# A change to a kernel

A Trainium2 kernel in raw Bass. Each change is traced through the code before it is run; then its result is given, and at the end why.

## The inputs

From the reference program:

~~~python
D_MODEL = 1024
BATCH = 1
SEQ = 1024
DEPTH = 1
D_MIX = D_MODEL
D_CONV = D_MIX // 2
CONV_GROUPS = 8
D_GLA = D_MIX - D_CONV
GLA_HEADS = 4
HEAD_V = D_GLA // GLA_HEADS
HEAD_K = HEAD_V // 2
D_GLA_K = GLA_HEADS * HEAD_K
GATE_RANK = 16
GATE_NORMALIZER = 16.0
CHUNK = 64
D_FF = 2816
CONV_WIDTH = 3
EPS = 1e-6
SPLIT_SIZES = (D_CONV, D_CONV, D_CONV,
               D_GLA_K, D_GLA_K, D_GLA, D_GLA,
               GATE_RANK, GATE_RANK)
D_IN = sum(SPLIT_SIZES)
N_MIXERS = 2
RMS_EPS = 1e-6
MLA_HEADS = 8
QK_NOPE_DIM = 128
QK_ROPE_DIM = 64
V_HEAD_DIM = 128
Q_LORA_RANK = 384
KV_LORA_RANK = 256
ROPE_THETA = 10000.0
Q_BLOCK = 128
MLA_WIDTH = MLA_HEADS * V_HEAD_DIM
MLA_QK_DIM = QK_NOPE_DIM + QK_ROPE_DIM
MLA_IN_WIDTH = Q_LORA_RANK + KV_LORA_RANK + QK_ROPE_DIM + MLA_WIDTH
HYENA_WIDTH = D_MODEL
HYENA_ORDER = 2
SHORT_CONV = 3
POS_EMB_DIM = 33
POS_BANDS = (POS_EMB_DIM - 1) // 2
FILTER_HIDDEN = 64
N_DIRS = 2
DECAY_TARGET = 1e-2
FAST_DECAY_PCT = 0.3
def setup_inputs(seed=0):
    out = dict(first_inputs(seed))
    for name, value in second_inputs(seed + 1).items():
        if name != "x":
            out[name + "_2"] = value
    return out
def setup_inputs(seed=0):
    import zlib
    import numpy as np
    out = dict(_drawn_inputs(seed))
    spreads = {}
    factors = {'gate_bias_fwd': 4.613,
     'gate_bias_bwd': 4.299,
     'l0_norm_2': 8.0,
     'l0_q_norm_2': 8.0,
     'l0_kv_norm_2': 8.0,
     'final_norm_2': 5.9}
    for name, (base, spread) in spreads.items():
        noise = np.random.default_rng([zlib.crc32(name.encode()), seed]).standard_normal(out[name].shape)
        drawn = base * np.exp(spread * noise) if base else spread * noise
        out[name] = jnp.asarray(drawn.astype(out[name].dtype))
    for name, factor in factors.items():
        out[name] = (out[name] * factor).astype(out[name].dtype)
    return out
~~~

## The kernel

This version passes the check below. Parts that the changes do not touch are left out, as marked.

~~~python
from contextlib import ExitStack
import concourse.bass as bass
from concourse import mybir
ACT = mybir.ActivationFunctionType
ALU = mybir.AluOpType
AX = mybir.AxisListType
F32 = mybir.dt.float32
F32R = mybir.dt.float32r
U8 = mybir.dt.uint8
P = 128
T = 1024
HT = 512
# ... lines 13 to 17 left out
HEADS = 4
# ... lines 19 to 25 left out
QT, KVT = QR // P, KVR // P
# ... lines 27 to 50 left out
                 (FT - 1, "P5"), (FT - 1, "P4"), (FT - 1, "P3")]
SW_UNITS = [(q, kind) for q in range(SP, FT) for kind in KINDS]
SW_UNITS.insert(8, SW_UNITS.pop(6))
SW_TAKEN = [(q + back, part) for q in range(SP, FT + 1) for back, part in ((-1, "C22"), (-1, "C12"), (0, "C11"))
            if SP <= q + back < FT]
# ... lines 56 to 62 stand in the diff
PART = (3, 4, 0, 1, 2)
L0_SLOTS = (0, 1, 2, 3, 0, 1, 2, 3, 0, 1, 2, 3, 0, 1)
E_CONV = U_CONV
# ... lines 66 to 72 stand in the diff
C_BIAS = C_HN + 1
C_CA = C_BIAS + HEADS
C_CF = C_CA + 12
NC = C_CF + 6 * FT
LINE_PAD = 88
def block_kernel(nc, xT, w_units, cols, w_gate, cos_t, sin_t, ident_t, mask_t, outT):
    ctx = ExitStack()
    with ctx:
        def sem(name):
            return ctx.enter_context(nc.semaphore(name))
        def sb(name, shape, dt=F32):
            return ctx.enter_context(nc.sbuf_tensor(name, shape, dt))
        def over(*tensors):
            with ExitStack() as s:
                return [s.enter_context(nc.sbuf_tensor(*t)) for t in tensors]
        mix = nc.dram_tensor("mix", (12 * P, T), F32, kind="Internal").ap()
        resid1 = nc.dram_tensor("resid1", (KT, P, T), F32, kind="Internal").ap()
        resid2 = nc.dram_tensor("resid2", (KT, P, T), F32, kind="Internal").ap()
        down_sums = nc.dram_tensor("down_sums", (FT, P, 8, P), F32, kind="Internal").ap()
        acts = nc.dram_tensor("acts", (FT, P, T), F32, kind="Internal").ap()
        gates = nc.dram_tensor("gates", (MH, P, T), F32, kind="Internal").ap()
# ... lines 94 to 100 stand in the diff
        dec = sb("dec", [P, 2, NCH])
        sb("to_line", [P, LINE_PAD])
        wstage = sb("wstage", [P, STG, 8, P])
        wh = sb("wh", [P, RING, 8, P], F32R)
# ... lines 105 to 111 stand in the diff
            ("gc", [P, T], F32), ("qi", [P, T], F32), ("conv", [P, T], F32), ("prod", [P, T], F32))
        yo, = over(("yo", [P, KT, T], F32))
        yoh, = over(("yoh", [P, KT, T], F32R))
        _f, sw3 = over(("pad12", [P, 6, T], F32), ("sw3", [P, 8, P], F32R))
        ch, gspill = over(("ch", [P, CT, T], F32R), ("gspill", [P, 3, T], F32))
        _c, qnh, qnl, qps = over(("pad2", [P, CT, T], F32), ("qnh", [P, 2, HT], F32R),
                                 ("qnl", [P, 2, HT], F32R), ("qps", [P, 2, HT], F32R))
        sb("region1", [P, 8 * T])
        hh, hl = over(("hh", [P, KT, T], F32R), ("hl", [P, KT, T], F32R))
        hhf, hlf = over(("hhf", [P, KT, T], F32), ("hlf", [P, KT, T], F32))
        ybh, ybl = over(("ybh", [P, 4, T], F32R), ("ybl", [P, 4, T], F32R))
        _e, wy = over(("pad9", [P, 8, T], F32), ("wy", [P, 8, 8, P], F32R))
        pth, ptl, vh, vl, pp = over(
            ("pth", [P, TT, HT], F32R), ("ptl", [P, TT, HT], F32R), ("vh", [P, TT, 2 * P], F32R),
            ("vl", [P, TT, 2 * P], F32R), ("pp", [P, 4, T], F32))
        y3, res = over(("y3", [P, KT, T], F32), ("res", [P, KT, T], F32))
        sb("region2", [P, 16 * T])
        yah, yal, cum, m01, lr, wg = over(
            ("yah", [P, 4, T], F32R), ("yal", [P, 4, T], F32R), ("cum", [P, HEADS, T], F32),
            ("m01", [P, T], F32), ("lr", [P, T], F32), ("wg", [P, HEADS, P], F32))
        _l, lrh, _m, lrl, wgl, wgh = over(
            ("pad18", [P, 3, T], F32), ("lrh", [P, T], F32R), ("pad19", [P, 9, T], F32), ("lrl", [P, T], F32R),
            ("wgl", [P, HEADS, P], F32R), ("wgh", [P, HEADS, P], F32R))
        spill, _y, sgo, _z, spv, scf, scb = over(
            ("spill", [P, 3, T], F32), ("pad3", [P, 4, T], F32), ("sgo", [P, T], F32), ("pad4", [P, HEADS, T], F32),
            ("spv", [P, NCH, P], F32), ("scf", [P, HT], F32), ("scb", [P, HT], F32))
        _i, rks, rkw = over(("pad15", [P, 4, T], F32), ("rks", [P, KT, 32], F32), ("rkw", [P, KT, 32], F32))
        _w, xr = over(("pad5", [P, 12, T], F32), ("xr", [P, 2, T], F32))
        uu, t3h, t3l, t4l, t1h, t1l, cc = over(
            ("uu", [P, 2, T], F32), ("t3h", [P, 4, HT], F32R), ("t3l", [P, 4, HT], F32R), ("t4l", [P, 4, HT], F32R),
            ("t1h", [P, 4, HT], F32R), ("t1l", [P, 4, HT], F32R), ("cc", [P, 3, T], F32))
        _g, t3f, t4f, _h, t1f = over(("pad13", [P, 4, T], F32), ("t3f", [P, 4, HT], F32), ("t4f", [P, 4, HT], F32),
                                     ("pad14", [P, 2, T], F32), ("t1f", [P, 4, HT], F32))
        early, = over(("early", [P, 2, 8, P], F32R))
        _j, late = over(("pad16", [P, 8, T], F32), ("late", [P, 8, HT], F32))
        _x, wx = over(("pad8", [P, 8, T], F32), ("wx", [P, 4, 8, P], F32R))
        _k, kw = over(("pad17", [P, 4, T], F32), ("kw", [P, KT, ROPE], F32))
        kph, kpl, cost, sint, cl, cq, acc = over(
            ("kph", [P, T], F32R), ("kpl", [P, T], F32R), ("cost", [P, T], F32), ("sint", [P, T], F32),
            ("cl", [P, CT, T], F32R), ("cq", [P, CT, T], F32), ("acc", [P, T], F32))
        _a, _b, knh, knl, rope, qpb = over(
            ("pad6", [P, 4, T], F32), ("pad7", [P, CT, T], F32), ("knh", [P, 2, T], F32R),
            ("knl", [P, 2, T], F32R), ("rope", [P, 2, HT], F32), ("qpb", [P, 2, HT], F32R))
        sb("region3", [P, 15 * T])
        psum = ctx.enter_context(nc.psum_tensor("psum", [P, 8, HT], F32))
        kot, vv, sc = ko, vt, sq[:, 1, :]
# ... lines 158 to 162 left out
        def slot(n):
            return psum[:, 2 * n:2 * n + 2, :].rearrange("p a b -> p (a b)")
# ... lines 165 to 182 left out
        sums_of = {kind: sq[:, n // 2, n % 2 * HT:n % 2 * HT + HT].rearrange("p (k m) -> p k m", k=4)
                   for n, kind in enumerate(("P5", "P6", "P7", "P3"))}
# ... lines 185 to 304 left out
        def last_out(m, half):
            return bank(7) if m == half == 0 else slot(m % 3)[:, half * HT:half * HT + HT]
# ... lines 307 to 322 left out
        def gate_place(m):
            return gspill[:, m % 3, :] if m < 6 else sq[:, m % 2, :]
# ... lines 325 to 346 left out
        sc_ready, o_done, osq_ready, osum_done = sem("sc_ready"), sem("o_done"), sem("osq_ready"), sem("osum_done")
# ... lines 348 to 354 left out
        w_sum, val_taken, halves_done = sem("w_sum"), sem("val_taken"), sem("halves_done")
        up_evac, tap_sum, act_silu, a_mul = sem("up_evac"), sem("tap_sum"), sem("act_silu"), sem("a_mul")
        act_out = [sem(f"act_out{j}") for j in range(2)]
        a_hi, a_lo, down_done = sem("a_hi"), sem("a_lo"), sem("down_done")
# ... lines 359 to 364 stand in the diff
        y_even, y_odd = sem("y_even"), sem("y_odd")
        rope_in, rope_part, kp_sum, kp_hi, kp_lo = sem("rope_in"), sem("rope_part"), sem("kp_sum"), sem("kp_hi"), sem("kp_lo")
        csq_ready, cacc_step, csum_done, c_root, c_rstd = sem("csq_ready"), sem("cacc_step"), sem("csum_done"), sem("c_root"), sem("c_rstd")
        c_norm, c_hi, c_lo = sem("c_norm"), sem("c_hi"), sem("c_lo")
# ... lines 369 to 390 left out
        OPENING = tuple((at, where, kind, 6 + j % 2) for j, (at, where, kind, _b) in enumerate(PIECES[0]))
# ... lines 392 to 399 left out
        def pieces(pair, par, step, place, last):
            base, found = pair * PAIR + (len(AHEAD) + len(PIECES[0]) * par), []
            order = order_of(pair, par)
            for j, (at, where, kind, bk) in enumerate(order):
# ... lines 404 to 409 left out
        def out_of_6(pair, par, step):
            last = max(j for j, p in enumerate(order_of(pair, par)) if p[0] <= step and p[3] == 6)
            return pair * PAIR + (len(AHEAD) + len(PIECES[0]) * par) + last + 1
        @block.sync
        def _(sync):
# ... lines 415 to 506 left out
            def store_sums(i):
                sync.wait_ge(sums_made, RANKS + 4 * i + 4)
                for upper in range(2):
                    sync.dma_start(down_sums[DK * upper + i], sum_set(i)[upper]).then_inc(sums_out, DMA)
            def load_right(i):
# ... lines 512 to 516 left out
                elif n == 1:
# ... lines 518 to 522 left out
                elif n == 2:
# ... lines 524 to 576 left out
        def _(pool):
            pool.memset(ones[:, :], 1.0)
# ... lines 579 to 587 left out
            def split_one(u):
                high, low = place(u)
                if u not in BY_ACT:
# ... lines 591 to 593 left out
                    pool.tensor_tensor(high, stage(u), ones[:, :].unsqueeze(1).to_broadcast([P, 8, P]),
# ... lines 595 to 598 left out
                pool.tensor_tensor(low, stage(u), high.bitcast(F32), ALU.subtract).then_inc(w_split, 1)
            def key_differences(h):
# ... lines 601 to 605 left out
                for rows, last, signal in ((slice(0, CH), CH - 1, to_first), (slice(CH, P), 0, to_last)):
                    pool.tensor_tensor(ko3[rows], c3[rows, :, last:last + 1].to_broadcast([CH, NCH, CH]),
                                       c3[rows], ALU.subtract).then_inc(signal, 1)
# ... lines 609 to 643 left out
            for h in range(HEADS - 1):
                pool.wait_ge(yb_hi, h + 1)
                pool.tensor_tensor(ybl[:, h, :], cum[:, h, :], ybh[:, h, :].bitcast(F32),
                                   ALU.subtract).then_inc(yb_lo, 1)
# ... lines 648 to 669 left out
        def _(pe):
            SPLIT = ((wh, 0), (wh, 1), (wl, 0))
            def products(out, wslot, b, x, xk, start, stop):
                for n, (w, part) in enumerate(SPLIT):
# ... lines 674 to 682 left out
            def first_units():
                for k in range(KT):
                    pe.wait_ge(h_hi, k + 1)
                    for u in (1, 2):
                        if k == 0:
                            pe.wait_ge(w_split, u)
                        for n, (w, x) in enumerate(((wh, hh), (wl, hh), (wh, hl))):
                            if (u, n) == (1, 2):
                                pe.wait_ge(h_lo, k + 1)
                            for half in range(2):
                                t = slice(half * HT, half * HT + HT)
                                mm = pe.matmul(slot(u)[:, t], w[:, u, k, :], x[:, k, t], start=k == n == 0,
# ... lines 695 to 697 left out
            def ranks(part):
                for half in range(2):
                    t = slice(half * HT, half * HT + HT)
                    for j in range(4):
                        mm = pe.matmul(slot(3)[32 * j:32 * j + 32, t], rkw[:, 4 * part + j, :], xin[:, 4 * part + j, t],
                                       start=part == 0, stop=part == 1)
                return mm
            def half_products(out, parts, k, half, start, stop):
                t = slice(half * HT, half * HT + HT)
                for m, (w, part) in enumerate(((0, 0), (0, 1), (1, 0))):
# ... lines 708 to 710 left out
            def norm_sum_half(n, half, bk):
                t = slice(half * HT, half * HT + HT)
                pe.wait_ge(sq_used, (KT - 1) * (2 * n + half))
                pe.matmul(bank(bk), ones[:, :], root[:, t], start=True, stop=True).then_inc(norm_sum, 1)
            def sums(out, x, start=True, stop=True):
                for half in range(2):
                    t = slice(half * HT, half * HT + HT)
                    mm = pe.matmul(out[:, t], ones[:, :], x[:, t], start=start, stop=stop)
                return mm
            def sum_half(half, n, summed):
                t = slice(half * HT, half * HT + HT)
                pe.wait_ge(acc_step, summed * (KT - 1))
                pe.matmul(bank(n), ones[:, :], root[:, t], start=True, stop=True).then_inc(half_sum, 1)
# ... lines 724 to 729 left out
            sums(slot(0), root[:, :]).then_inc(norm_sum, 1)
            ranks(1).then_inc(unit_done, 1)
            def gate(g):
                pe.wait_ge(*((gate_evac, g) if g else (rank_low, 2)))
                for n, (w, x) in enumerate(((wgh, lrh), (wgh, lrl), (wgl, lrh))):
                    for half in range(2):
                        t = slice(half * HT, half * HT + HT)
                        mm = pe.matmul(slot(3)[:, t], w[:, g, :], x[:, t], start=n == 0, stop=n == 2)
                mm.then_inc(gate_done, 1)
            for u in range(RING, U_CONV):
                pe.wait_ge(w_split, u + 1)
                pe.wait_ge(*((evac, u - 2) if u > RING else (root_ready, 1)))
                unit(slot(u % 3), u % RING, H)
                if u in (3, 5, 7, 9):
                    gate(u // 2 - 1)
            def gla_keys(h):
                pe.wait_ge(kout_ready, h + 1)
                pe.wait_ge(sc_masked, 2 * h + 1)
                for n in range(TT):
                    mm = pe.transpose(slot(2)[:, n * P:(n + 1) * P], ko[:, n * P:(n + 1) * P], idn[:, :])
                mm.then_inc(kt_done, 1)
            def gla_values(h):
                pe.wait_ge(v_in, DMA * (h + 1))
                pe.wait_ge(sc_masked, 2 * h + 2)
                for n in range(TT):
                    mm = pe.transpose(slot(3)[:, n * P:(n + 1) * P], vt[:, n * P:(n + 1) * P], idn[:, :])
# ... lines 756 to 764 left out
            def gla_scores(h, s):
                if s == 0:
                    pe.wait_ge(qi_ready, h + 1)
                    pe.wait_ge(ki_ready, h + 1)
                    pe.wait_ge(*((osq_ready, h) if h else (evac, U_CONV - 1)))
# ... lines 770 to 778 left out
            def gla_output(h):
                pe.wait_ge(sc_ready, 2 * h + 2)
                pe.wait_ge(state_step, 30 * (h + 1))
                for n in range(TT):
                    tok = slice(n * P, (n + 1) * P)
                    pe.matmul(slot(2)[:, tok], vv[:, tok], sc[:, tok], start=n % 4 == 0, stop=False,
                              skip_group_check=True)
                    for c in (2 * n, 2 * n + 1):
                        tok = slice(c * CH, (c + 1) * CH)
                        mm = pe.matmul(slot(2)[:, tok], spv[:, c, :], qi[:, tok], start=False,
# ... lines 789 to 796 stand in the diff
                elif kind == "keys":
                    gla_keys(h)
                elif kind == "values":
                    gla_values(h)
                elif kind == "sums":
# ... lines 802 to 809 stand in the diff
                    if at in GLA_AT:
                        gla_piece(GLA_AT[at], c // 3)
                    if k == 0:
                        pe.wait_ge(w_split, U_CONV + c + 1)
                        pe.wait_ge(evac, E_CONV + c - 1 if c else E_CONV - 2)
                    mm = products(slot((c + 1) % 2), (U_CONV + c) % RING, k, H, k, k == 0, k == KT - 1)
                mm.then_inc(unit_done, 1)
            Y = [((yah, yal), k) for k in range(4)] + [((ybh, ybl), k) for k in range(4)]
            TILE_BANK = [(m + 2) % 8 for m in range(KT)]
            GLA_READ = ((evac, E_OUT - 1), (evac, E_OUT - 1), (osq_ready, HEADS), (osq_ready, HEADS), (oroot, HEADS),
                        (oroot, HEADS), (evac, E_OUT), (evac, E_OUT))
            def out_half(half, m, ks):
                t = slice(half * HT, half * HT + HT)
                high, low = place(U_OUT + half * KT + m)
                if ks[0] == 0:
# ... lines 825 to 828 left out
                for k in ks:
# ... lines 830 to 832 left out
                    for n, (w, x) in enumerate(((high, xh), (high, xl), (low, xh))):
                        mm = pe.matmul(bank(TILE_BANK[m]), w[:, k, :], x[:, xk, t], start=k == 0 and n == 0,
                                       stop=k == KT - 1 and n == 2)
                if ks[-1] == KT - 1:
                    mm.then_inc(unit_done, 1)
# ... lines 838 to 843 stand in the diff
                out_half(0, m, (KT - 1,))
            for m in range(5, KT):
                out_half(0, m, range(KT))
            for m in range(KT):
                out_half(1, m, range(KT))
# ... lines 849 to 889 left out
            def ff_unit(j, count):
                pe.wait_ge(w_split, count + (U_FF + 1))
                pe.wait_ge(up_evac, count - 3)
                unit(slot(j % 4), (j + 2) % RING, H)
# ... lines 894 to 913 left out
            def product(q, kind):
# ... lines 915 to 918 left out
                elif kind == "P2":
                    pe.wait_ge(up_evac, taken_after(q - 2, "C11") if q >= SP + 2 else 2 * q - 3)
                elif kind == "P5":
                    pe.wait_ge(up_evac, taken_after(q - 2, "C12") if q >= SP + 2 else 2 * q - 2)
                elif kind == "P3":
# ... lines 924 to 929 left out
                for k in range(4):
                    if q == SP and k % 2 == 0:
                        pe.wait_ge(sw_lo, made(SW_RIGHT[kind], k // 2))
                    for n, (w, x) in enumerate(((high, xh), (high, xl), (low, xh))):
# ... lines 934 to 938 left out
            def down_free(f, m):
                if f == 0:
                    pe.wait_ge(up_evac, taken_after(FT - 1, "C11"))
                elif f == 1:
                    pe.wait_ge(val_taken, NS)
                    pe.wait_ge(up_evac, taken_after(FT - 1, "C12"))
                elif f < 5:
# ... lines 946 to 950 left out
            def down(s):
# ... lines 952 to 955 left out
                for m in range(4):
                    if p == 0:
                        down_free(f, m)
                    for n, (w, x) in enumerate(((high, ah), (high, al), (low, ah))):
# ... lines 960 to 964 left out
                    elif p == DK - 1:
# ... lines 966 to 985 left out
            def project(out, wslot, b0, tiles, half):
                t = slice(half * HT, half * HT + HT)
                for n, k in enumerate(tiles):
                    for m, (w, x) in enumerate(((wh, ch), (wh, cl), (wl, ch))):
# ... lines 990 to 992 left out
            def piece(number, kind, bk, out_before, pair, par):
# ... lines 994 to 1002 left out
                elif kind[0] == "N":
                    mm = project(bank(bk), ring(u), 0, range(QT), half)
                elif kind[0] == "R":
                    mm = project(bank(bk), ring(u), QT, range(QT), half)
                else:
                    for n in range(2):
                        tok = slice((2 * half + n) * P, (2 * half + n + 1) * P)
                        for k in range(KVT):
                            for m, (x, w) in enumerate(((ch, wh), (cl, wh), (ch, wl))):
# ... lines 1012 to 1015 left out
            for j in range(5, len(L0_SLOTS)):
                if j == len(L0_SLOTS) - 1:
                    pe.wait_ge(evac, E_LAST - 2)
                    pe.wait_ge(c_lo, CT)
                    for number, kind in enumerate(FIRST):
# ... lines 1021 to 1025 left out
                unit(slot(L0_SLOTS[j]), ring(U_L0 + j), H)
                if j in (8, 9):
# ... lines 1028 to 1032 left out
                    sums(slot(3), (c_total, root[:, :])[j - 8]).then_inc(csum_done, 1)
            def scores(pair, par, n):
# ... lines 1035 to 1044 left out
                elif n % 4 == 0:
                    wait(pe, piece_out, pair * PAIR + (len(AHEAD) + len(PIECES[0]) * par + (1 if par else 2) * g))
                    pe.wait_ge(qp_lo, pair * 4 + (2 * g + par + 1))
                for half in range(2):
# ... lines 1049 to 1051 left out
                    for m, (a, b) in enumerate(((qnh, knh[:, par]), (qnh, knl[:, par]), (qnl, knh[:, par]),
                                                ((qps, qpb)[par], kph), ((qps, qpb)[par], kpl))):
                        mm = pe.matmul(slot(n % 2)[:, t], a[:, g, q], b[:, t], start=m == 0, stop=m == 4)
# ... lines 1055 to 1059 left out
            def turn(pair, par, n):
# ... lines 1061 to 1063 left out
                for k in range(TT):
                    if k in (0, TT // 2):
                        wait(pe, pt_lo, before - (k == 0))
                    mm = pe.transpose(slot(2)[:, k * P:(k + 1) * P], pp[:, n % 4, k * P:(k + 1) * P], idn[:, :])
                mm.then_inc(t_done, 1)
            def weigh(pair, par, g, out_before):
# ... lines 1070 to 1073 left out
                for k in range(TT):
                    for m, (w, x) in enumerate(((vh, pth), (vh, ptl), (vl, pth))):
# ... lines 1076 to 1086 left out
            def head_pair(pair, first, last):
                for par in range(2):
                    for n in range(8):
# ... lines 1090 to 1099 left out
                        elif not (first and par == 0):
# ... lines 1101 to 1114 left out
            def first_heads(m, ks):
                pe.wait_ge(w_split, U_LAST + m + 1)
                for k in ks:
                    pe.wait_ge(ol_ready, k + 1)
                    mm = last_products(m, k, (1,) if m == 0 and k < len(FILL_AT) else (0, 1))
                if ks[-1] == KT - 1:
# ... lines 1121 to 1142 left out
            def token_sums(part):
                out, blocks, first = bank(STAT_BANK[part]), PART_BLOCKS[part], PARTS[part].start
                pe.wait_ge(facc_step, KT - 1 + part)
                for n, x in enumerate((root[:, :], sq[:, 1, :])):
                    if n:
                        pe.wait_ge(fsq_ready, 3 * KT + 2 * part)
                    for b in range(blocks):
                        tok = slice(first + b * P, first + b * P + P)
                        mm = pe.matmul(out[:, b:b + 1], x[:, tok], ones[:, 0:1], start=n == b == 0,
# ... lines 1152 to 1159 left out
            for part in range(3):
                t = PARTS[part]
                for m in (KT - 2, KT - 1):
# ... lines 1163 to 1167 left out
                    for k in range(KT):
# ... lines 1169 to 1172 left out
                        for n, (w, high) in enumerate(SPLIT):
# ... lines 1174 to 1179 left out
        def _(act):
# ... lines 1181 to 1183 left out
            def high_and_square(src, gain, k, t, used, meanwhile=None):
                act.activation(hh[:, k, t], src, ACT.Copy, scale=col[:, gain + k:gain + k + 1]).then_inc(h_hi, 1)
# ... lines 1186 to 1189 left out
                act.activation(sq[:, k % 2, t] if k else root[:, t], src, ACT.Square).then_inc(sq_ready, 1)
            def weight_high(u, signal=None, by=1):
# ... lines 1192 to 1194 left out
                act.activation(place(u)[0], stage(u), ACT.Copy).then_inc(signal or w_act, by)
# ... lines 1196 to 1208 left out
            take_root(root[:, :], slot(0), D, 0, root_ready)
            act.wait_ge(const_in, 3 * DMA)
            act.activation(wgh[:, :, :], wg[:, :, :], ACT.Copy).then_inc(rank_high, 1)
            act.wait_ge(evac, 1)
            act.activation(lrh[:, :], lr[:, :], ACT.Copy).then_inc(rank_high, 1)
            def gate_logs(g):
                z = sq[:, g % 2, :]
# ... lines 1216 to 1255 left out
            def centre_tap(j):
                act.wait_ge(prod_ready, j + 1)
                act.activation(conv[:, :], prod[:, :], ACT.Copy,
                               scale=col[:, C_CA + 3 * j + 1:C_CA + 3 * j + 2]).then_inc(conv_mid, 1)
            def conv_high(j):
                act.wait_ge(conv_sum, j * 3 + 3)
                act.activation(yah[:, j, :], conv[:, :], ACT.Copy).then_inc(ya_hi, 1)
            def turned_kv(h):
                act.wait_ge(kt_done, h + 1)
                act.activation(kot[:, :], slot(2), ACT.Copy).then_inc(kot_ready, 1)
                act.wait_ge(vt_done, h + 1)
                act.activation(vv[:, :], slot(3), ACT.Copy).then_inc(vv_ready, 1)
            def head_root(h):
                act.wait_ge(osum_done, h + 1)
                if h:
                    act.wait_ge(o_norm, 3 * h - 1)
                take_root(root[:, :], slot(3), P, 1, oroot)
            def head_output(h):
                act.wait_ge(o_done, h + 1)
                act.activation(cum[:, h, :], slot(2), ACT.Copy)
# ... lines 1276 to 1281 stand in the diff
            for h in range(HEADS):
                if h:
                    head_root(h - 1)
                if h + 1 < HEADS:
                    decay_k(h + 1)
# ... lines 1287 to 1317 left out
            def out_tile(half, m):
                t = slice(half * HT, half * HT + HT)
                act.wait_ge(unit_done, U_OUT + half * KT + m + 1)
                act.activation(yo[:, m, t], bank((m + 2) % 8), ACT.Copy)
                if m >= 3:
                    act.wait_ge(acc_step, half * (KT - 1) + m - 2)
                act.activation(sq[:, m % 2, t] if m else root[:, t], bank((m + 2) % 8), ACT.Square).then_inc(evac, 1)
# ... lines 1325 to 1376 left out
            def ff_centre(p, s, counted):
# ... lines 1378 to 1382 left out
                act.activation((cc[:, 0, :], cc[:, 1 + p % 2, :])[s], uu[:, 1 - s, :], ACT.Copy,
# ... lines 1384 to 1395 left out
            def left_high(s):
# ... lines 1397 to 1399 left out
                act.activation(left_place(s)[0], left_stage(s), ACT.Copy).then_inc(w_act, 1)
            def right_half_high(s):
# ... lines 1402 to 1408 left out
                act.activation(ah[s % DEEP], right_source(s), ACT.Copy).then_inc(a_hi, 1)
# ... lines 1410 to 1412 left out
            def right_high(name, after, *free):
# ... lines 1414 to 1416 left out
                for piece in range(2):
                    k = slice(2 * piece, 2 * piece + 2)
                    act.activation(SW_HIGH[name][:, k, :], SW_FULL[name][:, k, :], ACT.Copy).then_inc(sw_hi, 1)
            def product_high(q, kind):
                u = product_unit(q, kind)
                if kind in sums_of:
                    act.wait_ge(w_sum, RANKS + 4 * (q - SP) + ("P5", "P6", "P7", "P3").index(kind) + 1)
# ... lines 1424 to 1428 left out
                act.activation(place(u)[0], product_source(q, kind), ACT.Copy).then_inc(w_act, 1)
            def snap(q, n):
# ... lines 1431 to 1433 left out
                elif n != 1 and q > SP:
                    act.wait_ge(up_evac, taken_after(q - 1, ("C11", None, "C22")[n]))
                elif n and (q, n) != (SP, 1):
                    act.wait_ge(up_evac, 2 * SP)
                act.activation(snap_place(q, n), bank(4 * (q % 2)), ACT.Copy).then_inc(sw_snap, 1)
            def value_taken(q):
                act.wait_ge(unit_done, product_done(q, "P4"))
                act.wait_ge(tap_sum, (q - 1) * 4 + (4 if q == SP else 2))
                act.activation(uu[:, 0, T0], bank(4 * (q % 2)), ACT.Copy).then_inc(val_taken, 1)
# ... lines 1443 to 1525 left out
            def taken(f, m):
                to = (m, T1) if f == 0 else (4 + m, T0) if f == 1 else (m, T0) if f == 2 else (4 + m, T1)
                phase_done(f, m)
                act.activation(yo[:, to[0], to[1]], bank(down_bank(f, m)), ACT.Copy).then_inc(y_even, 1)
            def squared(half, m):
# ... lines 1531 to 1533 left out
                elif not half:
# ... lines 1535 to 1539 left out
                act.activation(sq[:, m % 2, t] if m else root[:, t], yo[:, m, t], ACT.Square).then_inc(fsq_ready, 1)
# ... lines 1541 to 1592 left out
            for n in range(CT):
# ... lines 1594 to 1596 left out
                act.activation(sq[:, n % 2, :], c_tile(n), ACT.Square).then_inc(csq_ready, 1)
# ... lines 1598 to 1606 left out
            act.activation(kph[:, :], yo[:, 1, :], ACT.Copy).then_inc(kp_hi, 1)
# ... lines 1608 to 1610 left out
            for n in range(2):
                act.wait_ge(csum_done, n + 1)
                take_root((c_total, root[:, :])[n], slot(3), (QR, KVR)[n], 0, c_root)
                weight_high(U_L0 + 11 + n)
                for k in (range(QT), range(QT, CT))[n]:
# ... lines 1616 to 1618 left out
                    act.activation(ch[:, k, :], c_tile(k), ACT.Copy).then_inc(c_hi, 1)
# ... lines 1620 to 1624 left out
            def piece(number, kind, bk, out_before, pair, par):
                if kind[0] == "R":
                    g = int(kind[1])
                    act.wait_ge(qp_sum, pair * 2 + (3 if kind in AHEAD else 2))
                    for q in (qps, qpb):
                        act.activation(q[:, g, :], rope[:, 0, :], ACT.Copy).then_inc(qp_hi, 1)
# ... lines 1631 to 1635 left out
                elif kind[0] == "N":
# ... lines 1637 to 1639 left out
                act.activation(out, bank(bk), ACT.Copy).then_inc(piece_hi, 1)
            def normalise(pair, par, n):
                c = pair * 16 + (8 * par + n)
                act.wait_ge(s_inv, c + 1)
                act.activation(pp[:, n % 4, :], pp[:, n % 4, :], ACT.Copy,
                               scale=stat[:, n % 4, 3:4]).then_inc(p_ready, 1)
            def exponents(pair, par, n):
# ... lines 1647 to 1649 left out
                act.activation(pp[:, n % 4, :], slot(n % 2), ACT.Exp, bias=stat[:, n % 4, 1:2], scale=SOFT,
                               accum_out=stat[:, n % 4, 2:3]).then_inc(s_exp, 1)
            def turned(pair, par, n):
                act.wait_ge(t_done, pair * 16 + (8 * par + n + 1))
                q = slice(n % 4 * P, n % 4 * P + P)
                act.activation(pth[:, :, q], slot(2).rearrange("p (k q) -> p k q", k=TT),
                               ACT.Copy).then_inc(pt_hi, 1)
# ... lines 1657 to 1660 left out
            def load_head(k):
# ... lines 1662 to 1665 left out
                act.dma_start(sq[:, k % 2, :], heads[k]).then_inc(o_in[k % 2], DMA)
            def head_high(k):
                act.wait_ge(o_in[k % 2], DMA * (k // 2 + 1))
                act.activation(head_parts(k)[0], sq[:, k % 2, :], ACT.Copy).then_inc(oh_ready, 1)
# ... lines 1670 to 1673 left out
            def head_pair(pair, first, last):
                for par in range(2):
                    before = (pair, 0) if par else (pair - 1, 1)
                    for n in range(8):
                        if n:
                            normalise(pair, par, n - 1)
                        elif not (first and par == 0):
# ... lines 1681 to 1685 left out
                        elif not (first and par == 0):
# ... lines 1687 to 1728 left out
            for g in range(2):
                t = slice(g * HT, g * HT + HT)
                act.wait_ge(og_ready, 2 * MH - 1 + g)
                act.activation(head_parts(7)[0][:, t], root[:, t], ACT.Copy).then_inc(oh_ready, 1)
# ... lines 1733 to 1735 left out
            def final_tile(m, t, count):
# ... lines 1737 to 1739 left out
                act.activation(sq[:, m % 2, t], y3[:, m, t], ACT.Square).then_inc(fsq_ready, 1)
                act.activation(y3[:, m, t], y3[:, m, t], ACT.Copy,
# ... lines 1742 to 1754 left out
        def _(dve):
# ... lines 1756 to 1764 left out
            def low_of(src, gain, k, t, count):
                dve.wait_ge(h_hi, count)
                dve.scalar_tensor_tensor(hl[:, k, t], src, col[:, gain + k:gain + k + 1], f32(hh[:, k, t]),
                                         ALU.mult, ALU.subtract).then_inc(h_lo, 1)
            def scaled(out, src, signal):
                dve.tensor_tensor(out, src, rstd[0:out.shape[0], :], ALU.mult).then_inc(signal, 1)
            def first_low(u):
                dve.wait_ge(w_act, BY_ACT.index(u) + 1)
                dve.tensor_tensor(place(u)[1], stage(u), f32(place(u)[0]), ALU.subtract).then_inc(w_split, 1)
# ... lines 1774 to 1779 left out
            for k in range(KT):
# ... lines 1781 to 1785 left out
                if k:
                    dve.wait_ge(sq_ready, k + 1)
                    dve.tensor_tensor(root[:, :], root[:, :], sq[:, k % 2, :], ALU.add).then_inc(sq_used, 1)
# ... lines 1789 to 1796 left out
            scaled(lr[:, :], slot(3), evac)
            def biased(g):
                dve.wait_ge(gate_done, g + 1)
                dve.tensor_scalar(sq[:, g % 2, :], slot(3), col[:, C_BIAS + g:C_BIAS + g + 1], None,
                                  ALU.add).then_inc(gate_evac, 1)
            def summed_logs(g):
                z = sq[:, g % 2, :]
                dve.wait_ge(gate_fn, 3 * g + 3)
                dve.scalar_tensor_tensor(z, z, 0.0, root[:, :], ALU.min, ALU.subtract).then_inc(la_ready, 1)
# ... lines 1806 to 1810 left out
            def rank_lows():
                dve.wait_ge(rank_high, 1)
                dve.tensor_tensor(wgl[:, :, :], wg[:, :, :], f32(wgh[:, :, :]), ALU.subtract).then_inc(rank_low, 1)
                dve.wait_ge(rank_high, 2)
                dve.tensor_tensor(lrl[:, :], lr[:, :], f32(lrh[:, :]), ALU.subtract).then_inc(rank_low, 1)
            dve.wait_ge(m01_set, 3)
            for u in range(1, U_CONV):
# ... lines 1818 to 1821 left out
                scaled(spill[:, j, :], slot(u % 3), evac)
# ... lines 1823 to 1834 left out
            def gated_input(j):
                dve.wait_ge(unit_done, j * 3 + (U_CONV + 1))
                scaled(gc[:, :], slot(1 - j % 2), evac)
            def convolved(j):
                tap = lambda n: col[:, C_CA + 3 * j + n:C_CA + 3 * j + n + 1]
                dve.wait_ge(unit_done, j * 3 + (U_CONV + 2))
                scaled(prod[:, :], slot(j % 2), evac)
# ... lines 1842 to 1850 left out
            def gated_conv(j):
                dve.wait_ge(unit_done, j * 3 + (U_CONV + 3))
                scaled(gc[:, :], slot(1 - j % 2), evac)
# ... lines 1854 to 1859 left out
            def conv_low(j):
                dve.wait_ge(ya_hi, j + 1)
                dve.tensor_tensor(yal[:, j, :], conv[:, :], f32(yah[:, j, :]), ALU.subtract).then_inc(ya_lo, 1)
# ... lines 1863 to 1885 left out
            def head_norm(h):
                out, go = cum[:, h, :], (kq if h == HEADS - 1 else sgo)[:, :]
                dve.wait_ge(o_norm, 3 * h + 1)
                dve.tensor_tensor(out, out, root[:, :], ALU.mult).then_inc(o_norm, 1)
                dve.wait_ge(o_norm, 3 * h + 2)
# ... lines 1891 to 1897 stand in the diff
                    gated_conv(h - 1)
                    conv_low(h - 1)
                    head_inverse(h - 1)
                gated_input(h)
                states(h)
# ... lines 1903 to 1908 stand in the diff
            head_norm(HEADS - 1)
            dve.wait_ge(yb_hi, HEADS)
            dve.tensor_tensor(ybl[:, HEADS - 1, :], cum[:, HEADS - 1, :], f32(ybh[:, HEADS - 1, :]),
                              ALU.subtract).then_inc(yb_last, 1)
# ... lines 1913 to 1918 left out
            def out_added(half, m):
# ... lines 1920 to 1923 left out
                dve.tensor_tensor(root[:, t], root[:, t], sq[:, m % 2, t], ALU.add).then_inc(acc_step, 1)
            def residual_tile(n, half, k, post, gain):
# ... lines 1926 to 1937 left out
                def squares(k):
                    dve.wait_ge(sq_ready, KT + before + k + 1)
                    dve.wait_ge(sq_used, (KT - 1) * (2 * n - 1 + half) + k - 1)
                    dve.tensor_tensor(root[:, t], root[:, t], sq[:, k % 2, t], ALU.add).then_inc(sq_used, 1)
# ... lines 1942 to 1979 left out
            def projected(p, s):
                dve.wait_ge(unit_done, U_FF + 2 * p + s + 1)
                if p or s:
                    scaled(uu[:, 1 - s, :], slot((2 * p + s) % 4), up_evac)
# ... lines 1984 to 2004 left out
            def right_sum(out, a, b, after):
                dve.wait_ge(sw_sum, after)
                dve.tensor_tensor(out, a, b, ALU.subtract).then_inc(sw_sum, 1)
            def right_low(name, *pieces):
                for piece in pieces:
                    k = slice(2 * piece, 2 * piece + 2)
                    dve.wait_ge(sw_hi, made(name, piece))
                    dve.tensor_tensor(SW_LOW[name][:, k, :], SW_FULL[name][:, k, :], f32(SW_HIGH[name][:, k, :]),
                                      ALU.subtract).then_inc(sw_lo, 1)
            def product_low(q, kind):
                u = product_unit(q, kind)
                dve.wait_ge(w_act, BY_ACT.index(u) + 1)
                dve.tensor_tensor(place(u)[1], product_source(q, kind), f32(place(u)[0]), ALU.subtract).then_inc(w_split, 1)
            def left_sums(q):
# ... lines 2019 to 2021 left out
                dve.tensor_tensor(sums_of["P5"], b[:, 0:4], b[:, 4:8], ALU.add).then_inc(w_sum, 1)
                dve.wait_ge(w_sum, RANKS + 4 * (q - SP) + 1)
                dve.tensor_tensor(sums_of["P6"], sums_of["P5"], a[:, 0:4], ALU.subtract).then_inc(w_sum, 1)
                dve.tensor_tensor(sums_of["P7"], a[:, 0:4], b[:, 0:4], ALU.subtract).then_inc(w_sum, 1)
                dve.wait_ge(w_sum, RANKS + 4 * (q - SP) + 2)
                dve.tensor_tensor(sums_of["P3"], a[:, 4:8], sums_of["P6"], ALU.subtract).then_inc(w_sum, 1)
# ... lines 2028 to 2035 left out
            def block_sums(i):
                low, high = sum_set(i)
                dve.wait_ge(sums_in, DMA * (HEADS + 2 * (i + 1)))
                dve.tensor_tensor(high[:, 1], low[:, 1], high[:, 1], ALU.add).then_inc(sums_made, 1)
                dve.tensor_tensor(low[:, 1], low[:, 0], low[:, 1], ALU.subtract).then_inc(sums_made, 1)
                dve.wait_ge(sums_made, RANKS + 4 * i + 1)
                dve.tensor_tensor(low[:, 0], high[:, 1], low[:, 0], ALU.subtract).then_inc(sums_made, 1)
                dve.wait_ge(sums_made, RANKS + 4 * i + 3)
                dve.tensor_tensor(high[:, 0], high[:, 0], low[:, 0], ALU.subtract).then_inc(sums_made, 1)
            def left_low(s):
                high, low = left_place(s)
                dve.wait_ge(w_act, BY_ACT.index(U_DOWN + s) + 1)
                dve.tensor_tensor(low, left_stage(s), f32(high), ALU.subtract).then_inc(w_split, 1)
            def half_sum_of(f, p):
                if f < 3:
                    dve.wait_ge(*right_loaded((f + 1) * DK + p))
                    dve.tensor_tensor(right_x[p], (right_z, right_w, right_y)[f][p], right_x[p],
                                      ALU.subtract).then_inc(sw_sum, 1)
                else:
                    dve.tensor_tensor(right_w[p], right_w[p], right_z[p], ALU.subtract).then_inc(sw_sum, 1)
            def a_low(s):
                dve.wait_ge(a_hi, s + 1)
                dve.tensor_tensor(al[s % DEEP], right_source(s), f32(ah[s % DEEP]), ALU.subtract).then_inc(a_lo, 1)
# ... lines 2059 to 2063 left out
            def later(job):
# ... lines 2065 to 2067 left out
                elif job == "T3":
                    right_sum(b["T3"], b["B22"], b["T2"], KT)
                elif job == "T2":
                    right_sum(b["T2"], b["B22"], b["T1"], KT + 2)
                elif job == "T4":
                    right_sum(b["T4"], b["B21"], b["T2"], KT + 3)
                elif job in ("T1 low", "T3 low"):
# ... lines 2075 to 2080 left out
            for p in range(SP - 1):
# ... lines 2082 to 2098 left out
                elif 2 <= p < SP - 2:
# ... lines 2100 to 2171 left out
            def added(half, m):
# ... lines 2173 to 2176 left out
                dve.tensor_tensor(root[:, t], root[:, t], sq[:, m % 2, t], ALU.add).then_inc(acc_step, 1)
            for s in range(7, DOWNS):
                a_low(s)
                f, p = divmod(s, DK)
                if s == 5 * DK + 1:
                    dve.wait_ge(early_high, 2)
                    dve.tensor_tensor(place(U_L0)[1], stage(U_L0), f32(place(U_L0)[0]), ALU.subtract).then_inc(early_low, 1)
# ... lines 2184 to 2213 left out
            dve.tensor_tensor(place(U_L0 + 1)[1], stage(U_L0 + 1), f32(place(U_L0 + 1)[0]), ALU.subtract).then_inc(w_split, 2)
# ... lines 2215 to 2243 left out
            for n in range(CT):
                if n == CT - 1:
                    key_taken()
                if n:
                    dve.wait_ge(unit_done, U_L0 + (n + 1 if n < CT - 1 else CT + 1))
                    scaled(c_tile(n), slot(L0_SLOTS[n if n < CT - 1 else CT]), evac)
                dve.wait_ge(csq_ready, n + 1)
                total = c_total if n < QT else root[:, :]
                if n in (0, QT):
                    dve.tensor_copy(total, sq[:, n % 2, :]).then_inc(cacc_step, 1)
                else:
                    dve.wait_ge(cacc_step, n)
                    dve.tensor_tensor(total, total, sq[:, n % 2, :], ALU.add).then_inc(cacc_step, 1)
            def gate_tile(m):
# ... lines 2258 to 2262 left out
                scaled(gate_place(m), slot(L0_SLOTS[6 + m]), evac)
# ... lines 2264 to 2269 left out
            dve.tensor_tensor(kpl[:, :], yo[:, 1, :], f32(kph[:, :]), ALU.subtract).then_inc(kp_lo, 1)
            dve.wait_ge(kp_lo, 1)
            for n in range(2):
# ... lines 2273 to 2280 left out
                for k in tiles:
                    dve.wait_ge(c_hi, k + 1)
                    dve.tensor_tensor(cl[:, k, :], c_tile(k), f32(ch[:, k, :]), ALU.subtract).then_inc(c_lo, 1)
# ... lines 2284 to 2287 left out
            def low(dst, src, high_, count, wait, signal):
                dve.wait_ge(wait, count)
                dve.tensor_tensor(dst, src, f32(high_), ALU.subtract).then_inc(signal, 1)
# ... lines 2291 to 2298 left out
            def one_low(q, half, high, highs, lows):
                dve.wait_ge(qp_hi, high)
                for a, b in zip(highs, lows):
                    low = dve.tensor_tensor(q[b:b + 32, half, :], rope[a:a + 32, 0, :], f32(q[a:a + 32, half, :]),
                                            ALU.subtract)
# ... lines 2304 to 2306 left out
            def piece(number, kind, bk, out_before, pair, par):
# ... lines 2308 to 2315 left out
                elif kind[0] == "N":
# ... lines 2317 to 2326 left out
            def maxima(pair, par, n):
                c = pair * 16 + (8 * par + n)
                dve.wait_ge(s_done, c + 1)
                dve.reduce_max(stat[:, n % 4, 0:1], slot(n % 2), AX.X).then_inc(s_max, 1)
# ... lines 2331 to 2349 left out
            def head_pair(pair, first, last):
                for par in range(2):
                    before = (pair, 0) if par else (pair - 1, 1)
                    for n in range(8):
# ... lines 2354 to 2362 left out
                        elif not (first and par == 0):
# ... lines 2364 to 2371 left out
            def head_low(k):
                low(head_parts(k)[1], sq[:, k % 2, :], head_parts(k)[0], k + 1, oh_ready, ol_ready)
# ... lines 2374 to 2392 left out
            for m in range(KT - 2):
                dve.wait_ge(unit_done, U_LAST + m + 1)
                dve.wait_ge(*residual_in(m))
                if m:
                    dve.tensor_tensor(y3[:, m, :], slot(m % 3), res[:, m, :], ALU.add).then_inc(evac, 1)
# ... lines 2398 to 2401 left out
                add_squares(root[:, :], sq[:, m % 2, :], m, facc_step, m)
# ... lines 2403 to 2419 left out
            def part_added(part):
# ... lines 2421 to 2423 left out
                dve.tensor_tensor(root[:, t], root[:, t], sq[:, 0, t], ALU.add).then_inc(facc_step, 1)
# ... lines 2425 to 2451 left out
def _units(np, inputs):
# ... lines 2453 to 2485 left out
    def head(h):
# ... lines 2487 to 2490 left out
        keys = [ukv[P * kk:P * kk + P, 256 * h:256 * h + P] for kk in range(KVT)]
# ... lines 2492 to 2545 left out
~~~

## The check

Each version is built for the chip and then run in the instruction-level simulator with its race detector on. The run must end, and the outputs must be finite and agree with the reference within bounds. A version can fail by a data race, a semaphore race, a deadlock, NaN or inf, wrong values, a read of memory that it has not written, or a refusal by the build. The simulator fills memory that was never written with NaN and refuses most reads of bytes that still belong to an earlier tile.

## Change 1, to the kernel above

~~~diff
--- before.py
+++ after.py
@@ -56,7 +56,8 @@
 SW_TAKEN[0:2] = [(SP, "C22"), (SP, "C11")]
 SW_MADE = ("T1", "T3", "B11", "B21", "T2", "T4", "B22")
 SW_RIGHT = {"P1": "B11", "P2": "B21", "P3": "B22", "P4": "T4", "P5": "T1", "P6": "T2", "P7": "T3"}
-RANKS = 2
+OSQ = 2
+RANKS = OSQ + HEADS
 LEFT_AT = ((0, 0), (1, 0), (1, 1), (0, 1))
 SUMS = SP + 5
 HALF_AT = tuple(5 * DK + n for n in (9, 10, 12, 13, 15, 16, 18, 19))
@@ -66,7 +67,7 @@
 E_OUT = U_OUT
 E_L0 = E_OUT + 2 * KT
 E_LAST = E_L0 + 14
-GLA_AT = {0: "scores0", 2: "scores1", 4: "keys", 6: "values", 10: "sums", 21: "output", 23: "norm"}
+GLA_AT = {0: "scores0", 1: "norm", 4: "scores1", 5: "keys", 8: "values", 11: "sums", 21: "output"}
 C_PRE, C_POST, C_FPRE, C_FPOST, C_L0, C_FIN = (KT * n for n in range(6))
 C_CN = 6 * KT
 C_HN = C_CN + CT
@@ -94,7 +95,9 @@
         heads = nc.dram_tensor("heads", (MH, P, T), F32, kind="Internal").ap()
         col = sb("col", [P, NC])
         idn = sb("idn", [P, P])
-        ones = sb("ones", [P, P])
+        ones, = over(("ones", [P, P], F32))
+        ones_r, = over(("ones_r", [P, P], F32R))
+        sb("region_ones", [P, P])
         epsc = sb("epsc", [P, 2])
         mask = sb("mask", [P, 2, HT], U8)
         stat = sb("stat", [P, 4, 4])
@@ -105,7 +108,9 @@
         wl = sb("wl", [P, RING, 8, P], F32R)
         rstd = sb("rstd", [P, T])
         root = sb("root", [P, T])
-        sq = sb("sq", [P, 2, T])
+        sq, = over(("sq", [P, 2, T], F32))
+        sql, = over(("sql", [P, 2, T], F32R))
+        sb("region0", [P, 2 * T])
         xin, = over(("xin", [P, KT, T], F32))
         ko, vt, ki, kq, gc, qi, conv, prod = over(
             ("ko", [P, T], F32), ("vt", [P, T], F32), ("ki", [P, T], F32), ("kq", [P, T], F32),
@@ -359,6 +364,7 @@
         sums_made = sem("sums_made")
         early_high, early_low = pad_set, halves_done
         rank_high, rank_low = sums_made, w_sum
+        osq_high, osq_low = sums_made, w_sum
         left_in, sums_in, sums_out = (q_in, k_in, v_in, const_in), spilled[0], spilled[1]
         def left_loaded(s):
             return left_in[s % 4], DMA * ((2 * HEADS, 2 * HEADS, HEADS, 3)[s % 4] + s // 4 + 1)
@@ -789,8 +795,12 @@
                                        stop=c % 8 == 7, skip_group_check=True)
                 mm.then_inc(o_done, 1)
             def gla_norm(h):
-                pe.wait_ge(osq_ready, h + 1)
-                sums(slot(3), sq[:, 0, :]).then_inc(osum_done, 1)
+                pe.wait_ge(osq_low, OSQ + h + 1)
+                for n, x in enumerate((yah[:, 3, :], sql[:, 0, :])):
+                    for half in range(2):
+                        t = slice(half * HT, half * HT + HT)
+                        mm = pe.matmul(slot(3)[:, t], ones_r[:, :], x[:, t], start=n == 0, stop=n == 1)
+                mm.then_inc(osum_done, 1)
             def gla_piece(kind, h):
                 if kind in ("scores0", "scores1"):
                     gla_scores(h, int(kind[-1]))
@@ -802,8 +812,8 @@
                     gla_sums(h)
                 elif kind == "output":
                     gla_output(h)
-                else:
-                    gla_norm(h)
+                elif h:
+                    gla_norm(h - 1)
             for c in range(12):
                 for k in range(KT):
                     at = c % 3 * KT + k
@@ -838,6 +848,8 @@
             for ks in ((0, 1, 2), (4,), (3,), (5,), (6,)):
                 for m in range(3):
                     out_half(0, m, ks)
+                    if m == ks[0] == 0:
+                        gla_norm(HEADS - 1)
             for m in range(3, 5):
                 out_half(0, m, range(KT - 1))
             for m in range(5):
@@ -1276,6 +1288,8 @@
                 if h:
                     act.wait_ge(osum_done, h)
                 act.activation(sq[:, 0, :], slot(2), ACT.Square).then_inc(osq_ready, 1)
+                act.wait_ge(osq_ready, h + 1)
+                act.activation(yah[:, 3, :], sq[:, 0, :], ACT.Copy).then_inc(osq_high, 1)
             def output_high(h):
                 act.wait_ge(o_norm, 3 * h + 3)
                 act.activation(ybh[:, h, :], cum[:, h, :], ACT.Copy).then_inc(yb_hi, 1)
@@ -1891,7 +1905,12 @@
                 dve.wait_ge(*((g_in[1], DMA) if h == HEADS - 1 else (g_in[0], DMA * (h + 1))))
                 dve.scalar_tensor_tensor(out, out, col[:, C_HN:C_HN + 1], go, ALU.mult,
                                          ALU.mult).then_inc(o_norm, 1)
+            def square_low(h):
+                dve.wait_ge(osq_high, OSQ + h + 1)
+                dve.tensor_tensor(sql[:, 0, :], sq[:, 0, :], f32(yah[:, 3, :]), ALU.subtract).then_inc(osq_low, 1)
             for h in range(HEADS):
+                if h:
+                    square_low(h - 1)
                 masked(h, 0)
                 masked(h, 1)
                 if h:
@@ -1903,6 +1922,7 @@
                 if h:
                     head_norm(h - 1)
                 convolved(h)
+            square_low(HEADS - 1)
             gated_conv(HEADS - 1)
             conv_low(HEADS - 1)
             head_inverse(HEADS - 1)
~~~

### Trace

1. The diff, in order.
   - Constants: `OSQ = 2`, and `RANKS` goes from 2 to 6.
   - `GLA_AT`: norm moves from 23 to 1, scores1 from 2 to 4, keys from 4 to 5, values from 6 to 8, sums from 10 to 11. Output stays at 21.
   - `ones` gains the F32R alias `ones_r` under `region_ones`. `sq` gains the F32R alias `sql` under `region0`.
   - `osq_high` is `sums_made` and `osq_low` is `w_sum`.
   - PE: `gla_norm` becomes F32R products of `ones_r` with `yah[:, 3, :]` and `sql[:, 0, :]` into slot(3), banks 6 and 7. It runs for head h-1 at step 1 of head h, and for head 3 inside the output phase.
   - ACT: `head_output` adds a copy of `sq[:, 0, :]` into `yah[:, 3, :]`.
   - DVE: `square_low` writes `sql[:, 0, :]`, at the top of heads 1 to 3 and once after the loop.

2. Layout. `over` opens tensors and closes them again, so the next `over` starts at the same address, and `region0` with [P, 2*T] then holds exactly the `sq` bytes. `region_ones` holds P floats, as before. The space taken is unchanged.

3. Is `ones_r` written before PE reads it? `pool.memset(ones[:, :], 1.0)` fills the same bytes. PE already reads `ones` in `sums(slot(0), root[:, :])`, much earlier in its queue than any `gla_norm`. The value 1.0 loses nothing in a reduced format. The bytes are written under the F32 name only. The Trainium skill does not say that an F32R operand needs a producer of that dtype, so no refusal follows from a printed line, though this stays a small risk.

4. Operands. `yah[:, 3, :]` is an F32R output of an ACT Copy, as in `conv_high`. `sql` is an F32R output of a DVE subtract, as `yal` is. Each matmul has 512 columns in one bank, with start at n=0 and stop at n=1 per bank. High plus low restores the square to close to fp32, so the sum keeps its accuracy.

5. Is the subtract over its own input safe? `sql[:, 0, :]` covers exactly the bytes of `sq[:, 0, :]`, element on element with no shift, and the op has two tensor inputs, which excludes the split-half port mode. ACT's Copy has finished reading, because DVE waits `osq_high` first.

6. Semaphore counts, `sums_made`. ACT raises it twice for `rank_high`, then once per head: 3, 4, 5, 6. `square_low(h)` waits 2+h+1, so 3 to 6. `square_low(3)` waits 6 on DVE before DVE's own `block_sums` raise it, and those wait `RANKS + 4 * i + 1` = 7 for i=0. The second writer therefore starts only after all ACT increments.

7. `w_sum`: DVE alone raises it, 2 for the ranks and then 3 to 6. PE waits 3 to 6. Later waits such as `RANKS + 4 * (q - SP) + 1` start at 7. The `rank_low` wait of 2 in `gate` stays right. Every printed user moves with `RANKS`.

8. ACT neighbours. The Square raises `osq_ready`, ACT waits for h+1, then copies, so the read after write on one engine is closed. For h>0, `act.wait_ge(osum_done, h)` precedes the Square, so norm(h-1) has read both `sql` and `yah[:, 3, :]` before either is rewritten.

9. Who else owns `yah[:, 3, :]`? It lies at 3T to 4T of region3. `lrh` sits after `pad18` of 3T, so exactly there. Its last PE reader is gate(3) at u=9, and the first new write follows `o_done` 1, later on the same PE queue. `spill` ends at 3T, and `sgo` is at 7T. Neither touches it.

10. First trip, h=0: at step 1 of c=0 `elif h` is false, so nothing is issued. Output(0) at step 21 gives `o_done` 1, ACT squares and copies, and DVE after `convolved(0)` runs `square_low(0)`. PE at c=3, step 1 waits `w_sum` 3. Before it, k=0 of c=3 needs evac `E_CONV + 2`, which `convolved(0)` supplies. No cycle appears there.

11. Middle trip, h=2: PE runs scores0(2) at 0 and norm(1) at 1. Scores0 needs `osq_ready` 2, raised by the Square that read slot(2), so slot(2) is free. Norm(1) writes slot(3), where values(1) was read by `turned_kv` and norm(0) by `head_root(0)`. Both reads precede `head_output(1)` if ACT follows the printed loop top, and norm(1) waits on that output through `w_sum`. Scores1(2) at 4 must wait for `head_root(1)`; its wait is in left-out lines, and the earlier layout, with scores1 just after the norm as well, needed the same one.

12. Does norm after scores0 close a cycle? ACT opens iteration h with `head_root(h - 1)`, which waits for `osum_done` h. PE reaches that norm only after scores0(h), which waits `qi_ready` and `ki_ready` h+1. If ACT made the decay of head h inside iteration h, everything would stop. The printed line is `decay_k(h + 1)` in iteration h, so the key decay for h is made one iteration earlier. The query part is in left-out lines, and the DVE loop makes no `qi`. No printed line shows a cycle.

13. Other order checks: c=3h+1 waits evac `E_CONV + 3h`, made by `gated_conv(h - 1)` after `masked(h, 1)`, which needs scores1(h) at step 4 of c=3h. That is earlier on PE, so it closes. The keys at 5 and values at 8 keep their order behind the masks.

14. Last head: DVE after `convolved(3)` runs `square_low(3)`, then `gated_conv(3)`. PE finishes c=11, runs out_half(0, 0, (0, 1, 2)) in bank 2 and then norm(3) in banks 6 and 7. Bank 2 needs evac `E_OUT - 1`, given by `convolved(3)`. Tiles m=4 and 5 use banks 6 and 7 and wait `(oroot, HEADS)`, which follows `head_root(3)`. Banks are safe.

15. After norm(3), who overwrites its inputs? `sq[:, 0, t]` is next written by `out_tile` m=2, behind `unit_done` of a later PE matmul. That closes. `yah[:, 3, :]` is overwritten by `conv_high(3)`, whose own wait is only `conv_sum` 12. DVE reaches it after `square_low(3)`, but no printed line there orders PE's norm(3). The order must come from ACT running `head_root(3)`, with its `osum_done` 4 wait, before `conv_high(3)`. In the loop `head_root(h - 1)` stands at the top of the iteration; the tail is left out. If the tail keeps that order, the read is closed. PE reads k=3 after k=4, so a late `conv_high(3)` fits and blocks nothing: norm(3) precedes that read on PE.

16. Weighing: every printed count, alias and bank closes. The riskiest access is PE's read of `yah[:, 3, :]` for head 3 against `conv_high(3)`, closed by `act.wait_ge(osum_done, h + 1)` in `head_root` if that stands first in the unprinted ACT tail. Second is the decay order of step 12, a hang if wrong. No fault follows from the printed lines, so the forecast is a pass.

Verdict before the run: it passes the check (chance of passing: 71 in 100).

### Result

The version read memory that it had not written, or went out of bounds.

~~~text
RuntimeError: Attempt to read data for sbuf tensor ones_r (id: 9) accessed memory that's potentially conflicting with
  - ones (line 88, 
~~~

## Trying a fix

The message, which is cut after "line 88,", refuses a read of `ones_r` (id 9) because its bytes conflict with `ones`. The bytes are written by `pool.memset(ones[:, :], 1.0)` under `ones` alone. Change 1 laid `ones_r` over them, and `gla_norm` reads `ones_r[:, :]`, a tensor that nothing writes. Step 3 saw the single writer but weighed only the dtype. `sql` and `yah[:, 3, :]` lack this slip: each is written under its own name. A repair must give `ones_r` its own write, ordered before `gla_norm`, while `ones` stays readable under its own name for the later sums, so the two need separate bytes. An ACT Copy after the first `take_root` suits: slot(0) there holds PE's sum made with `ones`, and the later `osq_high` and `osq_low` carry the write to PE.

~~~diff
--- before.py
+++ after.py
@@ -76,5 +76,5 @@
 C_CF = C_CA + 12
 NC = C_CF + 6 * FT
-LINE_PAD = 88
+LINE_PAD = 24
 def block_kernel(nc, xT, w_units, cols, w_gate, cos_t, sin_t, ident_t, mask_t, outT):
     ctx = ExitStack()
@@ -96,7 +96,6 @@
         col = sb("col", [P, NC])
         idn = sb("idn", [P, P])
-        ones, = over(("ones", [P, P], F32))
-        ones_r, = over(("ones_r", [P, P], F32R))
-        sb("region_ones", [P, P])
+        ones = sb("ones", [P, P])
+        ones_r = sb("ones_r", [P, P], F32R)
         epsc = sb("epsc", [P, 2])
         mask = sb("mask", [P, 2, HT], U8)
@@ -1220,4 +1219,5 @@
             act.wait_ge(ones_set, 1)
             take_root(root[:, :], slot(0), D, 0, root_ready)
+            act.activation(ones_r[:, :], ones[:, :], ACT.Copy)
             act.wait_ge(const_in, 3 * DMA)
             act.activation(wgh[:, :, :], wg[:, :, :], ACT.Copy).then_inc(rank_high, 1)
~~~

`ones_r` gets its own bytes and a writer, and every PE read of it follows an ACT increment issued after that Copy. No count changes. The new tensor takes 512 bytes a partition; the shorter `LINE_PAD` gives back 256, so 256 more are needed, which likely fit. The greater risk is what the first fault hid: the order of the query decay and of the last `conv_high`, both in left-out lines. A pass is somewhat more likely than not. Chance of passing: 66 in 100.

The patched version passed the check.

The run confirms that a separately written `ones_r` cures the refused read; the patched version was not run on a chip. PE reads 1.0 either way, because the memset had already put 1.0 in the aliased bytes, so the patch quiets the check and changes no value that PE reads. It costs an ACT Copy and 256 more bytes a partition; `LINE_PAD = 24` was not tested alone. "so the two need separate bytes" is false, as is "must give `ones_r` its own write": `high.bitcast(F32)` shows a second dtype on one tensor, so one tensor read through a bitcast is another possible repair. That `take_root` comes after the sum in slot(0) rests on a left-out wait ahead of it; the patch also prints `act.wait_ge(ones_set, 1)` ahead of the Copy, but the increment of `ones_set` is in left-out lines.

## Why change 1 failed

The rule comes from the statement of the check: the simulator refuses most reads of bytes that still belong to an earlier tile, and the message applies this to the tensors `ones_r` and `ones`, so here a write under one name does not serve a read under the other. Before the change PE read `ones` under the name that `pool.memset` had written. `sql` obeys the rule, because DVE writes `sql[:, 0, :]` before PE reads it.

The printed evidence shows an objection by the checker only. The Trainium skill's SBUF page describes an operand as a start address with step and count pairs, with no tensor name. No chip run of the failing version is shown.

The trace in hindsight. Step 3 went wrong. It reached the right line and wrote "The bytes are written under the F32 name only", then tested only whether F32R needs a producer of that dtype. It took equal bytes to be enough for a legal read, although the statement of the check gives the rule and the diff prints a reader of `ones_r` with no writer of it. Its conclusion that "no refusal follows from a printed line" was therefore false.

Step 2 found that the aliases share their bytes, and that overlap is what the message reports.

Step 16 then ranked `yah[:, 3, :]` and the decay order as the main risks. The patched version keeps both orders and passed. Step 16's claim that "every printed count, alias and bank closes" was false for the `ones_r` alias, and so was its "No fault follows from the printed lines".

To carry over. When a change adds a second tensor name over existing bytes, find before each read the last write to those bytes and see that it was made under the name that is read; for most reads a write through the other name does not count for this simulator, while a tensor with its own bytes and its own ordered write passed here.
